# A change to a kernel

A Trainium2 kernel in raw Bass. Each change is traced through the code before it is run; then its result is given, and at the end why.

## The inputs

From the reference program:

~~~python
D_MODEL = 1024
BATCH = 1
SEQ = 1024
DEPTH = 1
N_MEM = 256
D_MIX = D_MODEL
RET_WIDTH = D_MIX // 2
RET_HEADS = 4
RET_HEAD_DIM = RET_WIDTH // RET_HEADS
POOL_WIDTH = D_MIX - RET_WIDTH
POOL_WINDOWS = (2, 4, 8, 16)
POOL_GROUP = POOL_WIDTH // len(POOL_WINDOWS)
IN_COLS = 4 * RET_WIDTH + POOL_WIDTH
CHUNK = 128
ROPE_BASE = 10000.0
XA_HEADS = 4
XA_HEAD_DIM = D_MODEL // XA_HEADS
D_FF = ((8 * D_MODEL // 3 + 255) // 256) * 256
CONV_WIDTH = 3
EPS = 1e-6
DEPTH_2 = 2
N_A_LAYERS = DEPTH_2 // 2
N_B_LAYERS = DEPTH_2 - N_A_LAYERS
HEAD_DIM = 128
GDN_HEADS = D_MODEL // HEAD_DIM
GDN_DK = HEAD_DIM
GDN_DV = HEAD_DIM
GDN_WIDTH = GDN_HEADS * HEAD_DIM
CONV_K = 4
CHUNK_2 = 64
FOX_HEADS = D_MODEL // HEAD_DIM
FOX_WIDTH = FOX_HEADS * HEAD_DIM
Q_BLOCK = 128
_drawn_inputs = setup_inputs
def setup_inputs(seed=0):
    out = dict(first_inputs(seed))
    for name, value in second_inputs(seed + 1).items():
        if name != "x":
            out[name + "_2"] = value
    return out
def setup_inputs(seed=0):
    import zlib
    import numpy as np
    out = dict(_drawn_inputs(seed))
    spreads = {}
    factors = {'ret_gn_g': 5.262,
     'xa_norm_g': 8.0,
     'mem_norm_g': 8.0,
     'ffn_norm_g': 3.037,
     'ffn_conv_b': 6.038,
     'kv_k_norm_2': 3.038,
     'fox_q_norm_2': 4.098}
    for name, (base, spread) in spreads.items():
        noise = np.random.default_rng([zlib.crc32(name.encode()), seed]).standard_normal(out[name].shape)
        drawn = base * np.exp(spread * noise) if base else spread * noise
        out[name] = __import__('jax').numpy.asarray(drawn.astype(out[name].dtype))
    for name, factor in factors.items():
        out[name] = (out[name] * factor).astype(out[name].dtype)
    return out
~~~

## The kernel

This version passes the check below. Parts that the changes do not touch are left out, as marked.

~~~python
import math
from contextlib import ExitStack
import numpy as np
import concourse.bass as bass
from concourse import mybir
F32 = mybir.dt.float32
F32R = mybir.dt.float32r
I32 = mybir.dt.int32
ALU = mybir.AluOpType
ACT = mybir.ActivationFunctionType
AX_X = mybir.AxisListType.X
P = 128
S = 1024
D = 1024
KT = D // P
HALF = 512
NB = S // P
EPS = 1e-6
N_MEM = 256
RET_HEADS, RET_DH = 4, 128
XA_HEADS, XA_DH = 4, 256
POOL_WINDOWS = (16, 8, 4, 2)
# ... lines 23 to 27 left out
FOX_HEADS, FOX_D = 8, 128
CONV_K = 4
LEVELS = (16, 32, 64)
BLK = 16
MASKED = 1e30
T_RET = 0
T_WOUT = T_RET + 4 * RET_HEADS + len(POOL_WINDOWS)
# ... lines 35 to 39 left out
T_XO = T_XQ + KT
T_FF = T_XO + KT
T_GDN = T_FF + 2 * PAIRS + 2 * FF_STEPS
# ... lines 43 to 47 left out
EV_XQ = EV_MEM + 2 * KT
EV_FF = EV_XQ + KT
# ... lines 50 to 74 left out
CONST_COLS = _n
N_AB = 2 * GDN_HEADS
N_SMALL = N_AB + FOX_HEADS
# ... lines 78 to 82 left out
def shape_constants():
    i = np.arange(P)
    row, col = i[:, None], i[None, :]
# ... lines 86 to 96 left out
def build(nc, w_stream, x_t, mem_t, positions, vecs, rows, small_w, pool_w, consts, x_spill, c_rows, out):
    ctx = ExitStack()
    with ctx:
        def sb(name, shape, dt=F32):
            return ctx.enter_context(nc.sbuf_tensor(name, shape, dt))
        def sem(name):
            return ctx.enter_context(nc.semaphore(name))
        raw = [sb(f"w_raw{i}", [P, KT, P]) for i in range(2)]
        whi = [sb(f"w_hi{i}", [P, KT, P], F32R) for i in range(2)]
        wlo = [sb(f"w_lo{i}", [P, KT, P], F32R) for i in range(2)]
        const = sb("const", [P, CONST_COLS])
        vec = sb("vec", [P, VEC_COLS])
        row = sb("row", [P, N_SMALL])
        poolw = sb("poolw", [P, 4, P])
        small_raw = sb("small_raw", [P, KT, N_SMALL])
# ... lines 112 to 122 left out
        hhi = sb("h_hi", [P, KT, S], F32R)
        hlo = sb("h_lo", [P, KT, S], F32R)
        xres = sb("xres", [P, KT, S])
        H = sb("head", [P, 4, S])
        N = sb("norm", [P, 4, S])
        with nc.sbuf_tensor("yt", [P, KT, S], F32) as yt:
# ... lines 129 to 167 left out
        POOL_U, POOL_B = [X[:, 5 * S + i * W_POOL:5 * S + (i + 1) * W_POOL] for i in range(2)]
        POOL_C, POOLED = Nf[:, 0:W_POOL], Nf[:, W_POOL:W_POOL + S]
        FP = S + 2
        gp = [ctx.enter_context(nc.psum_tensor(f"gemm{i}", [P, S], F32)) for i in range(2)]
# ... lines 172 to 176 left out
        def vc(name, i):
            return vec[:, VEC_AT[name] + i:VEC_AT[name] + i + 1]
# ... lines 179 to 186 left out
        vec_loaded, const_loaded = sem("vec_loaded"), sem("const_loaded")
# ... lines 188 to 190 left out
        w_gained, w_hi_done, w_split = sem("w_gained"), sem("w_hi_done"), sem("w_split")
        small_step, small_split = sem("small_step"), sem("small_split")
        eps_set = sem("eps_set")
        pe_slot = sem("pe_slot")
        tile_out, tile_added = sem("tile_out"), sem("tile_added")
        sq_ready, sq_added = sem("sq_ready"), sem("sq_added")
# ... lines 197 to 200 left out
        h_hi_done, h_lo_done = sem("h_hi_done"), sem("h_lo_done")
# ... lines 202 to 243 left out
        NMIX, NMEM, NXA, NFF, NFIN, NGDN, NGP, NFOX, NFP = range(9)
        S_MIX, S_FF, S_GDN, S_GP, S_FOX, S_FP = range(6)
        W_MIX, W_FF, W_GDN, W_FIN, W_GP, W_FOX, W_FP = range(7)
        HMIX, HRET, HMEM, HXA, HXO, HFF, HGDN, HGO, HFOX, HFO = range(10)
# ... lines 248 to 278 left out
        GDN_TILE = (1, 0, 2, 3)
# ... lines 280 to 283 left out
        def _(sp):
            for t in range(2):
                sp.dma_start(raw[t][:, :, :], w_stream[t]).then_inc(w_loaded[t], 16)
                if t == 0:
                    for k in range(KT):
                        sp.dma_start(xres[:, k, :], x_t[k]).then_inc(x_loaded[k], 16)
            def load_pair(i):
                for t in range(2):
                    sp.wait_ge(w_split, 2 * i + t - 1)
# ... lines 293 to 297 left out
            for n in range(T_FOX - T_GDN):
                t, src = T_GDN + n, T_GDN + n
                if t < T_GO:
                    src = T_GDN + n // 4 * 4 + GDN_TILE[n % 4]
                sp.wait_ge(w_split, t - 1)
                sp.dma_start(raw[t % 2][:, :, :], w_stream[src]).then_inc(w_loaded[t % 2], 16)
# ... lines 304 to 334 left out
                    sp.dma_start(chunks(TT), whole(tt_plane)).then_inc(tt_in, 16)
            with sp.Fori(T_FOX // 2, T_END // 2) as i:
                load_pair(i)
        @block.gpsimd
        def _(pool):
            nc.gpsimd.memset(unit_col[:, :], 1.0).then_inc(eps_set, 1)
# ... lines 341 to 349 stand in the diff
                nc.gpsimd.tensor_tensor(whi[s][:, :, :], raw[s][:, :, :], unit, ALU.mult).then_inc(w_hi_done, 1)
                pool.wait_ge(w_hi_done, t + 1)
# ... lines 352 to 359 stand in the diff
            gain = vec[:, VEC_AT["kv_g"]:VEC_AT["kv_g"] + KT].rearrange("p (k a) -> p k a", a=1)
            nc.gpsimd.tensor_tensor(fcols, fcols, gain.broadcast_to([P, KT, FOX]), ALU.mult).then_inc(small_step, 1)
            pool.wait_ge(small_step, 1)
            nc.gpsimd.tensor_copy(small_hi[:, :, :], small_raw[:, :, :]).then_inc(small_step, 1)
            pool.wait_ge(small_step, 2)
            nc.gpsimd.tensor_tensor(small_lo[:, :, :], small_raw[:, :, :], small_hi[:, :, :].bitcast(F32),
                                    ALU.subtract).then_inc(small_split, 1)
            with pool.Fori(1, T_FOX // 2) as i:
                for s in range(2):
                    pool.wait_ge(pe_slot, 2 * i + s - 1)
                    split_slot(2 * i + s, s, i + 1)
            def fox_slot(i, j):
# ... lines 372 to 374 left out
                nc.gpsimd.tensor_tensor(raw[s][:, :, :], raw[s][:, :, :], gain.broadcast_to([P, KT, P]),
                                        ALU.mult).then_inc(w_gained, 1)
                pool.wait_ge(w_gained, 4 * i + (j + 1))
                pool.wait_ge(pe_slot, 4 * i + (t - 1))
                nc.gpsimd.tensor_tensor(whi[s][:, :, :], raw[s][:, :, :], unit, ALU.mult).then_inc(w_hi_done, 1)
                pool.wait_ge(w_hi_done, 4 * i + (t + 1))
                nc.gpsimd.tensor_tensor(wlo[s][:, :, :], raw[s][:, :, :], whi[s][:, :, :].bitcast(F32),
                                        ALU.subtract).then_inc(w_split, 1)
            def add_y(n, signal, tiles):
                for k in range(tiles):
                    pool.wait_ge(post_scaled, KT * n + k + 1)
                    nc.gpsimd.tensor_tensor(xres[:, k, :], xres[:, k, :], yt[:, k, :], ALU.add).then_inc(signal, 1)
# ... lines 387 to 393 left out
            with pool.Fori(T_FO // 2, T_END // 2) as i:
                for s in range(2):
                    pool.wait_ge(pe_slot, 2 * i + s - 1)
                    split_slot(2 * i + s, s, i + 1)
            add_y(1, out_ready, OUT_POOL)
        @block.tensor
        def _(pe):
            mm = nc.tensor.matmul
            def dot3(dst, w_hi, w_lo, a_hi, a_lo, first, last):
                mm(dst, w_hi, a_hi, start=first, stop=False)
                mm(dst, w_hi, a_lo, start=False, stop=False)
                return mm(dst, w_lo, a_hi, start=False, stop=last)
            def gemm_tile(t, b, a_hi, a_lo, width, fresh=None, among=None, s0=0):
                pe.wait_ge(w_split, t + 1)
                for k in range(KT):
                    if fresh is not None:
                        pe.wait_ge(h_lo_done, KT * fresh + k + 1)
                    for c in range(0, width, HALF):
                        w = min(HALF, width)
                        last = dot3(gp[b][:, c:c + w], whi[b][:, k, :], wlo[b][:, k, :],
                                    a_hi[:, k, c:c + w], a_lo[:, k, c:c + w], k == 0, k == KT - 1)
                        if k == KT - 1 and c + w == width:
# ... lines 416 to 421 stand in the diff
                    pe.wait_ge(w_split, t0 + m + 1)
                pe.wait_ge(h_lo_done, KT * prod + k + 1)
                dot3(gp[m][:, c:c + HALF], whi[m][:, k, :], wlo[m][:, k, :], hhi[:, k, c:c + HALF], hlo[:, k, c:c + HALF],
                     k == 0, False)
            def last_groups(t0, prod, m, n_k=KT - 1):
                for k in range(n_k, KT):
                    pe.wait_ge(h_lo_done, KT * prod + k + 1)
                    for c in range(0, S, HALF):
                        last = dot3(gp[m][:, c:c + HALF], whi[m][:, k, :], wlo[m][:, k, :], hhi[:, k, c:c + HALF],
                                    hlo[:, k, c:c + HALF], False, k == KT - 1)
                last.then_inc(pe_slot, 1)
            def part_groups(t0, prod, order, ev, lo, hi):
                for i in range(lo, hi):
                    slab, c = i // 2, i % 2 * HALF
                    (m, k), b = order[slab], slab // KT % 2
                    if c == 0:
                        if slab % KT == 0:
                            pe.wait_ge(w_split, t0 + slab // KT + 1)
                        if k == 0 and m >= 2:
                            pe.wait_ge(tile_out, ev + m - 1)
                        pe.wait_ge(h_lo_done, KT * prod + k + 1)
                    last = dot3(gp[m % 2][:, c:c + HALF], whi[b][:, slab % KT, :], wlo[b][:, slab % KT, :],
                                hhi[:, k, c:c + HALF], hlo[:, k, c:c + HALF], k == 0, k == KT - 2 and m < PART)
                    if c and slab % KT == KT - 1:
                        last.then_inc(pe_slot, 1)
                    if c and k == KT - 2 and m < PART:
                        last.then_inc(share_mm, 1)
            def last_shares(t0, prod, ev, n):
                pe.wait_ge(w_split, t0 + KT)
                pe.wait_ge(h_lo_done, KT * (prod + 1))
                for f, m in enumerate(FINAL):
                    if 2 <= f < 4:
                        pe.wait_ge(tile_out, ev + PART + f - 1)
                    if f >= 4:
                        pe.wait_ge(share_added, PART * n + f - 3)
                    for c in range(0, S, HALF):
                        last = dot3(gp[m % 2][:, c:c + HALF], whi[1][:, f, :], wlo[1][:, f, :], hhi[:, KT - 1, c:c + HALF],
                                    hlo[:, KT - 1, c:c + HALF], m < PART, True)
                    last.then_inc(pe_slot if f == KT - 1 else share_mm, 1)
# ... lines 461 to 468 left out
            def norm_sum(j, width=S):
                pe.wait_ge(sq_added, KT * (j + 1))
                src = N[:, 2, :] if j != NMEM else H[:, 1, 0:N_MEM]
# ... lines 472 to 484 left out
            def ret_head(g, s):
                q, k = yt[:, g, :], H[:, g % 2, :]
                if s == 0:
# ... lines 488 to 491 left out
                    pe.wait_ge(tile_out, 4 * g + 3)
# ... lines 493 to 517 left out
            def pool_product(j):
                pe.wait_ge(pool_in, j + 1)
                if j:
                    pe.wait_ge(pool_y, j)
                for c in range(0, S, HALF):
                    last = mm(pa[:, c:c + HALF], poolw[:, j, :], POOLED[:, c:c + HALF], start=True, stop=True)
# ... lines 524 to 534 stand in the diff
                        pe.wait_ge(wide_out, 1)
                    if w:
                        ret_head(w - 1, s)
                    if w == RET and s in (28, 44, 60):
                        pool_product(s // 16 - 1)
# ... lines 540 to 552 stand in the diff
                t = T_WOUT + i
                if i >= 2:
                    kind_out, m_out = MIX_OUT[i - 2]
                    if kind_out == "x":
# ... lines 557 to 564 stand in the diff
                    norm_sum(NMEM, N_MEM)
            def xa_scores_of(g, f):
                u = 2 * g + f
                if u:
                    pe.wait_ge(xa_y, u)
                else:
                    pe.wait_ge(mem_v, 2)
                pe.wait_ge(tile_out, EV_XQ + 2 * g + 2)
# ... lines 573 to 594 left out
            def xa_among(w):
                def at(s):
                    if w == 0 and s == 14:
                        pe.wait_ge(sq_added, KT * (NXA + 1))
                        token_sums(pa[:, 0:NB], H[:, 0, :]).then_inc(norm_mm, 1)
                    if w == 0 and s == 18:
                        pe.wait_ge(norm_root, NXA + 1)
                        pe.wait_ge(tile_out, EV_MEM + 2 * KT)
# ... lines 603 to 615 left out
            for w in range(XA_HEADS + 1):
                among = xa_among(w)
                if w < XA_HEADS:
                    for j in range(2):
                        t = T_XQ + 2 * w + j
                        pe.wait_ge(tile_out, EV_XQ + 2 * w + j - 1)
                        gemm_tile(t, t % 2, hhi, hlo, S, HXA if w == j == 0 else None, among, 16 * j)
                else:
                    pe.wait_ge(tile_out, EV_XQ + KT)
                    for s in range(32):
                        among(s)
                        if s < XO_EARLY:
                            early_group(T_XO, HXO, s, KT - 2)
            for m in range(KT):
# ... lines 630 to 634 left out
                else:
                    gemm_tile(t, t % 2, hhi, hlo, S)
            def up_at(i):
                for q in range(4):
                    pe.wait_ge(tile_out, 4 * i + (EV_FF + q - 1))
                    gemm_tile(6 * i + (T_FF - 2 + q), q % 2, hhi, hlo, S)
            def down_at(i, b, t0):
                for a in range(2):
                    t = t0 + a
                    pe.wait_ge(w_split, t + 1)
                    for q in range(4):
# ... lines 646 to 649 left out
                            pe.wait_ge(down_ev, 8 * i + (m - 1))
                        for k in range(2):
                            for c in range(2):
                                last = dot3(ps[m % 2][:, c * HALF:(c + 1) * HALF], whi[a][:, 2 * q + k, :], wlo[a][:, 2 * q + k, :],
                                            act_hi[:, 2 * b + k, c * HALF:(c + 1) * HALF],
# ... lines 655 to 669 stand in the diff
            up_at(2)
            down_at(1, 1, T_FF + 14)
            with pe.Fori(1, FF_STEPS // 2) as r:
                for b in range(2):
                    up_at(2 * r + b + 1)
                    down_at(2 * r + b, b, 12 * r + (6 * b + T_FF + 8))
            down_at(FF_STEPS - 1, (FF_STEPS - 1) % 2, T_GDN - 2)
            pe.wait_ge(down_ev, 8 * FF_STEPS)
            def narrow(c0, c1, done):
                pe.wait_ge(small_split, 1)
                for k in range(KT):
                    for c in range(0, S, HALF):
                        last = dot3(pa[0:c1 - c0, c:c + HALF], small_hi[:, k, c0:c1], small_lo[:, k, c0:c1],
                                    hhi[:, k, c:c + HALF], hlo[:, k, c:c + HALF], k == 0, k == KT - 1)
                last.then_inc(done, 1)
            def narrow_turn(w, src, done):
                for n in range(NB):
                    last = nc.tensor.transpose(pb[:, n * w:(n + 1) * w], ck(src[0:w, :], n), ident[0:w, 0:w])
                last.then_inc(done, 1)
            def gdn_start(s):
                if s == 30:
                    pe.wait_ge(sq_added, KT * (NGDN + 1))
# ... lines 692 to 836 left out
            for w in range(GDN + 1):
                among = gdn_among(w)
                if w < GDN:
                    for j in range(4):
                        t = T_GDN + 4 * w + j
                        pe.wait_ge(tile_out, EV_GDN + 4 * w + j - 1)
                        gemm_tile(t, t % 2, hhi, hlo, S, HGDN if w == j == 0 else None, among, 16 * j)
                else:
                    pe.wait_ge(tile_out, EV_GO)
# ... lines 846 to 851 left out
            pe.wait_ge(sq_added, KT * (NGP + 1))
# ... lines 853 to 855 left out
            def fox_start(s):
                if s == 30:
                    pe.wait_ge(sq_added, KT * (NFOX + 1))
# ... lines 859 to 902 left out
            def fox_among(w):
                g, h = w - 1, w
                def at(s):
# ... lines 906 to 929 left out
                    if s == 53:
                        pe.wait_ge(tile_out, EV_FOX + 4 * h + 3)
# ... lines 932 to 940 left out
            for w in range(FOX + 1):
                among = fox_among(w)
                if w < FOX:
                    for j in range(4):
                        t = T_FOX + 4 * w + j
                        pe.wait_ge(tile_out, EV_FOX + 4 * w + j - 1)
                        gemm_tile(t, t % 2, hhi, hlo, S, HFOX if w == j == 0 else None, among, 16 * j)
                else:
                    pe.wait_ge(tile_out, EV_FO)
# ... lines 950 to 953 left out
            pe.wait_ge(sq_added, KT * (NFP + 1))
# ... lines 955 to 958 left out
        def _(act):
# ... lines 960 to 966 left out
            def square(j, k, src):
                n = KT * j + k
                if n >= 2:
                    act.wait_ge(sq_added, n - 1)
                A(squares(j, k), src, ACT.Square).then_inc(sq_ready, 1)
            def root(j, width=S):
                act.wait_ge(norm_mm, j + 1)
                dst = N[:, 3, :] if j != NMEM else H[:, 1, N_MEM:2 * N_MEM]
                A(dst, pa[:, 0:width], ACT.Sqrt, bias=eps[:, 0:1], scale=1.0 / D).then_inc(norm_root, 1)
            def hi_parts(p, srcs, dst, waits=None, free=None):
                for k in range(KT):
                    if k == 0 and free is not None:
                        act.wait_ge(pe_slot, free)
                    if waits is not None:
                        act.wait_ge(waits[0], waits[1] + k)
                    A(dst[:, k, :], srcs(k), ACT.Copy).then_inc(h_hi_done, 1)
            def evac(t, ev, dst, b, func=ACT.Copy, width=S):
                act.wait_ge(pe_slot, t + 1)
                A(dst, gp[b][:, 0:width], func).then_inc(tile_out, 1)
            def part_out(order, lo, hi, n):
                for m in parts_done(order, lo, hi):
                    act.wait_ge(share_mm, (PART + KT - 1) * n + m + 1)
                    A(yt[:, m, :], gp[m % 2][:, :], ACT.Copy).then_inc(tile_out, 1)
            def shares_out(ev, n, norm):
                for f, m in enumerate(FINAL):
                    if f < 2:
                        act.wait_ge(share_mm, (PART + KT - 1) * n + PART + f + 1)
                        A(yt[:, m, :], gp[m % 2][:, :], ACT.Copy).then_inc(tile_out, 1)
                        act.wait_ge(tile_out, ev + PART + f + 1)
# ... lines 996 to 1000 left out
            act.wait_ge(eps_set, 2)
            act.wait_ge(vec_loaded, 16)
            for k in range(KT):
                act.wait_ge(x_loaded[k], 16)
                A(hhi[:, k, :], xres[:, k, :], ACT.Copy, scale=vc("mix_g", k)).then_inc(h_hi_done, 1)
            for k in range(KT):
# ... lines 1007 to 1012 stand in the diff
                    dst = (yt[:, h, :], H[:, h % 2, :])[j]
                    act.wait_ge(pe_slot, t + 1)
                    if h:
                        act.wait_ge(roped, 2 * (h - 1) + j + 1)
                    if j == 1 and h >= 2:
                        act.wait_ge(ret_scores, h - 1)
                    A(dst, gp[t % 2][:, :], ACT.Copy)
                    A(SWAPPED[j][0:64, :], gp[t % 2][64:P, :], ACT.Copy)
                    A(SWAPPED[j][64:P, :], gp[t % 2][0:64, :], ACT.Copy).then_inc(tile_out, 1)
                elif j == 2:
# ... lines 1023 to 1025 left out
                else:
                    act.wait_ge(tile_out, t + 1)
                    A(H[:, 2 + h % 2, :], H[:, 2 + h % 2, :], ACT.Silu).then_inc(z_gate, 1)
            def pool_scaled(j):
                act.wait_ge(pool_mm, j + 1)
                act.wait_ge(roped, 2 * RET)
                A(yt[:, 4 + j, :], pa, ACT.Copy, scale=vc("pool_scale", j)).then_inc(pool_y, 1)
            for w in range(RET + 1):
                g, h = w - 1, w
# ... lines 1035 to 1044 stand in the diff
                        act.wait_ge(angles, 1)
                        A(SIN[0:64, :], SIN[0:64, :], ACT.Sin, scale=-1.0)
                        A(SIN[64:P, :], SIN[64:P, :], ACT.Sin)
                        A(COS, COS, ACT.Sin).then_inc(rope_tab, 1)
                    if w == RET and s in (28, 44, 60):
                        pool_scaled(s // 16 - 1)
                    if g < 0:
                        continue
# ... lines 1053 to 1069 left out
            for k in range(KT):
                if k == 0:
                    act.wait_ge(pe_slot, T_WOUT)
# ... lines 1073 to 1078 left out
                A(hhi[:, k, :], yt[:, k, :], ACT.Copy).then_inc(h_hi_done, 1)
            act.wait_ge(h_lo_done, KT * (HRET + 1))
            act.dma_start(memx[:, :, :], mem_t).then_inc(mem_loaded, 16)
            for k in range(KT):
                act.dma_start(xres[:, k, :], x_t[k]).then_inc(x_loaded[k], 16)
# ... lines 1084 to 1088 left out
            def hi_gained(k):
                A(hhi[:, k, :], xres[:, k, :], ACT.Copy, scale=vc("xa_g", k)).then_inc(h_hi_done, 1)
            w_last = MIX_OUT.index(("x", KT - 1))
            for i, (kind, m) in enumerate(MIX_OUT):
# ... lines 1093 to 1095 left out
                else:
                    if i > w_last:
                        act.wait_ge(pe_slot, T_WOUT + w_last + 1)
                        for k in range(2 * (i - w_last - 1), 2 * (i - w_last)):
                            hi_gained(k)
                    dst = Nf[:, m * N_MEM:(m + 1) * N_MEM] if m < KT else \
                        H[:, 2:4, :].rearrange("p a (k m) -> p (a k) m", m=N_MEM)[:, m - KT, :]
                    evac(T_WOUT + i, 0, dst, (T_WOUT + i) % 2, ACT.Copy, N_MEM)
            def hi_y(k):
                if k == 0:
                    act.wait_ge(pe_slot, T_XO)
                act.wait_ge(xa_y, 2 * (k // 2) + 2)
                A(hhi[:, k, :], yt[:, k, :], ACT.Copy).then_inc(h_hi_done, 1)
# ... lines 1109 to 1147 left out
            for m in range(KT):
                if m == KT - 1:
                    act.wait_ge(pe_slot, T_FF)
                    for k in range(KT):
                        if k == KT - 1:
                            act.wait_ge(tile_added, 2 * KT)
                        A(hhi[:, k, :], xres[:, k, :], ACT.Copy, scale=vc("ffn_g", k)).then_inc(h_hi_done, 1)
                act.wait_ge(tile_added, KT + m + 1)
                square(NFF, m, xres[:, m, :])
            act.wait_ge(norm_mm, NFF + 1)
# ... lines 1158 to 1160 left out
            def up(i, b):
                for j in range(2):
                    act.wait_ge(ff_conv, 4 * i + (2 * j + 1))
                    A(H[:, 2 * j, :], H[:, 2 * j, :], ACT.Silu).then_inc(ff_gate, 1)
                    if j == 0 and not (isinstance(i, int) and i < 2):
                        act.wait_ge(pe_slot, 6 * i + (T_FF - 2))
# ... lines 1167 to 1175 left out
            for k in range(KT):
                act.wait_ge(down_ev, 8 * (FF_STEPS - 1) + k + 1)
                if k == 0:
                    act.wait_ge(pe_slot, T_GDN - 2)
                A(hhi[:, k, :], xres[:, k, :], ACT.Copy, scale=both_g[:, k:k + 1]).then_inc(h_hi_done, 1)
                act.dma_start(x_spill[k], xres[:, k, :]).then_inc(spilled, 16)
            for k in range(KT):
                square(NFIN, k, xres[:, k, :])
            for k in range(KT):
                n = KT * NGDN + k
                act.wait_ge(sq_added, n - 1)
                A(N[:, k % 2, :], xres[:, k, :], ACT.Square, scale=vc("final_g", k)).then_inc(sq_ready, 1)
# ... lines 1188 to 1219 left out
            def gdn_tile(h, j):
                n = 3 * h + j
                act.wait_ge(tile_out, EV_GDN + 4 * h + j + 1)
# ... lines 1223 to 1231 left out
                A(gdn_dst(h, j), (GP0, GP1)[n % 2][:, 3:3 + S], ACT.Copy,
                  scale=vc("gdn_w", (3 * 3 + GDN_TILE[j]) * GDN + h)).then_inc(gd_tap3, 1)
            def hi_y(k):
                if k == 0:
                    act.wait_ge(pe_slot, T_GO)
                act.wait_ge(y_done, Y_GDN + k + 1)
                A(hhi[:, k, :], yt[:, k, :], ACT.Copy).then_inc(h_hi_done, 1)
# ... lines 1239 to 1330 left out
            act.wait_ge(h_lo_done, KT * (HGO + 1))
            act.wait_ge(spilled, 16 * KT)
            for k in range(KT):
                act.dma_start(xres[:, k, :], x_spill[k]).then_inc(x_loaded[k], 16)
# ... lines 1335 to 1339 left out
            for k in range(KT):
                act.wait_ge(tile_added, 2 * KT + k + 1)
                if k == 0:
                    act.wait_ge(pe_slot, T_FOX)
                A(hhi[:, k, :], xres[:, k, :], ACT.Copy).then_inc(h_hi_done, 1)
                act.dma_start(x_spill[k], xres[:, k, :]).then_inc(spilled, 16)
# ... lines 1346 to 1350 left out
            def hi_y(k):
                if k == 0:
                    act.wait_ge(pe_slot, T_FO)
                act.wait_ge(fx_y, 2 * k + 2)
                A(hhi[:, k, :], yt[:, k, :], ACT.Copy).then_inc(h_hi_done, 1)
# ... lines 1356 to 1368 left out
            for w in range(FOX + 1):
                g, h = w - 1, w
                for s in range(65):
# ... lines 1372 to 1381 left out
                    if h < FOX and s == 50:
# ... lines 1383 to 1386 left out
                        act.dma_start(X4(1), c_rows[h:h + 1].rearrange("a n t -> a (n t)").broadcast_to([P, S])).then_inc(rows_moved, 16)
                    if h < FOX and s in (16, 32, 48, 64):
# ... lines 1389 to 1402 left out
                        else:
                            act.wait_ge(tile_out, EV_FOX + 4 * h + 4)
                            A(H[:, 2 + h % 2, :], H[:, 2 + h % 2, :], ACT.Silu).then_inc(z_gate, 1)
                        if j < 2:
                            act.wait_ge(tile_out, EV_FOX + 4 * h + j + 1)
# ... lines 1408 to 1429 left out
            act.wait_ge(h_lo_done, KT * (HFO + 1))
            act.wait_ge(spilled, 2 * 16 * KT)
            for k in range(KT):
                act.dma_start(xres[:, k, :], x_spill[k]).then_inc(x_loaded[k], 16)
            shares_out(EV_FO, 1, NFP)
            tokens_root(NFP, R_TMP)
            for k in range(KT):
# ... lines 1437 to 1440 left out
                act.dma_start(out[k], xres[:, k, :]).then_inc(stored, 16)
            act.wait_ge(stored, 16 * KT)
        @block.vector
        def _(dve):
# ... lines 1445 to 1451 left out
            def add_square(j, k):
                n = KT * j + k
                wide = j != NMEM
                ssq = H[:, 0, :] if j == NXA else N[:, 2, :] if wide else H[:, 1, 0:N_MEM]
                src = squares(j, k)
                dve.wait_ge(sq_ready, n + 1)
                if k == 0:
                    if j:
                        dve.wait_ge(norm_mm, j)
                    V.tensor_copy(ssq, src).then_inc(sq_added, 1)
                else:
                    dve.wait_ge(sq_added, n)
                    V.tensor_tensor(ssq, ssq, src, ALU.add).then_inc(sq_added, 1)
# ... lines 1465 to 1469 left out
            def lo_part(p, k, src, dst_hi, dst_lo):
                dve.wait_ge(h_hi_done, KT * p + k + 1)
                V.tensor_tensor(dst_lo[:, k, :], src, dst_hi[:, k, :].bitcast(F32), ALU.subtract).then_inc(h_lo_done, 1)
            def norm_to_h(j, p, c, src, gain, dst_hi, dst_lo):
# ... lines 1474 to 1478 left out
                for k in range(KT):
                    if k >= 2:
                        dve.wait_ge(h_lo_done, KT * p + k - 1)
                    if gain is None:
                        V.tensor_tensor(t(k), src(k), r, ALU.mult).then_inc(norm_scaled, 1)
                    else:
                        V.scalar_tensor_tensor(t(k), src(k), vc(gain, k), r, ALU.mult, ALU.mult).then_inc(norm_scaled, 1)
                    if k:
                        lo_part(p, k - 1, t(k - 1), dst_hi, dst_lo)
                lo_part(p, KT - 1, t(KT - 1), dst_hi, dst_lo)
            def xt(k):
                return xres[:, k, :]
# ... lines 1491 to 1496 stand in the diff
            done(V.tensor_scalar(yt[:, 5, :], yt[:, 5, :], vc("inv_freq", 0), None, ALU.mult))
            settle()
            for dst, shift in ((SIN, 0.0), (COS, 0.25)):
                done(V.tensor_scalar(yt[:, 4, :], yt[:, 5, :], 1.0 / (2 * math.pi), shift, ALU.mult, ALU.add))
                settle()
                done(V.tensor_scalar(yt[:, 4, :], yt[:, 4, :], ROUND_MAGIC, ROUND_MAGIC, ALU.add, ALU.subtract))
                settle()
                done(V.scalar_tensor_tensor(dst, yt[:, 4, :], -TWO_PI_HI, yt[:, 5, :], ALU.mult, ALU.add))
                settle()
                for part in (TWO_PI_MID, TWO_PI_LO):
                    done(V.scalar_tensor_tensor(dst, yt[:, 4, :], -part, dst, ALU.mult, ALU.add))
                    settle()
                done(V.tensor_scalar(dst, dst, shift * 2 * math.pi, math.pi, ALU.add, ALU.min))
                settle()
                if shift:
# ... lines 1512 to 1523 stand in the diff
            dve.wait_ge(const_loaded, 64)
            dve.wait_ge(rope_tab, 1)
            dve.wait_ge(wide_out, 1)
            for table in (SIN, COS):
                done(V.tensor_tensor(table, table, WIDE_MIX, ALU.mult))
            settle()
            def rope(h, j):
                x = (yt[:, h, :], H[:, h % 2, :])[j]
                scale = (1.0, RET_DH ** -0.5)[j]
                dve.wait_ge(tile_out, 4 * h + j + 1)
# ... lines 1534 to 1542 left out
            def ret_head(g, s):
# ... lines 1544 to 1566 left out
                if s == 19:
                    y = yt[:, g, :]
                    dve.wait_ge(y_wide, g + 1)
                    done(V.scalar_tensor_tensor(y, y, vc("gn_g", g), pb, ALU.mult, ALU.mult))
                    dve.wait_ge(z_gate, g + 1)
                    settle()
                    V.tensor_tensor(y, y, H[:, 2 + g % 2, :], ALU.mult).then_inc(y_done, 1)
            def pool(j, win):
                t, W = T_RET + 4 * RET + j, W_POOL
                dve.wait_ge(pe_slot, t + 1)
# ... lines 1577 to 1582 stand in the diff
                    done(V.tensor_tensor(dst[:, PAD:], src[:, PAD:], src[:, PAD - step:W - step], ALU.add))
                    settle()
                    src, dst = dst, (POOL_C if dst is POOL_B else POOL_B)
                    step *= 2
                if j:
                    dve.wait_ge(pool_mm, j)
                else:
                    dve.wait_ge(y_sums, RET)
                done(V.scalar_tensor_tensor(POOLED[:, PAD:], src[:, 2 * PAD:], 1.0 / win, POOL_U[:, 2 * PAD:], ALU.mult, ALU.subtract))
                done(V.tensor_tensor(POOLED[:, 0:PAD], src[:, PAD:2 * PAD], cn("pool_rcnt", j, PAD), ALU.mult))
                settle()
                V.tensor_tensor(POOLED[:, 0:PAD], POOLED[:, 0:PAD], POOL_U[:, PAD:2 * PAD], ALU.subtract).then_inc(pool_in, 1)
            for w in range(RET + 1):
                g, h = w - 1, w
                for s in range(69):
# ... lines 1598 to 1601 left out
                    if h < RET and s == 64:
                        t = T_RET + 4 * h + 3
                        dve.wait_ge(pe_slot, t + 1)
                        dve.wait_ge(tile_out, t)
                        if h >= 2:
                            dve.wait_ge(y_done, h - 1)
                        V.tensor_tensor(H[:, 2 + h % 2, :], gp[t % 2][:, :], WIDE_MIX, ALU.mult).then_inc(tile_out, 1)
                    if w == RET and s == 13:
                        dve.wait_ge(ret_out, RET)
                        dve.wait_ge(roped, 2 * RET)
                        V.memset(POOL_U[:, 0:PAD], 0.0)
                        V.memset(POOL_B[:, 0:PAD], 0.0)
                        V.memset(POOL_C[:, 0:PAD], 0.0).then_inc(pads_zero, 1)
# ... lines 1615 to 1621 stand in the diff
            def add_x(i, m):
                dve.wait_ge(pe_slot, T_WOUT + i + 1)
                dve.wait_ge(x_loaded[m], 32)
                V.tensor_tensor(xres[:, m, :], gp[(T_WOUT + i) % 2][:, :], xres[:, m, :], ALU.add).then_inc(tile_added, 1)
            for m in range(2):
                add_x(m, m)
            norm_to_h(NMEM, HMEM, KT, lambda k: memx[:, k, :], "mem_g", mem_hi, mem_lo)
            dve.wait_ge(h_lo_done, KT * (HMEM + 1))
            add_square(NXA, 0)
            for i, (kind, m) in enumerate(MIX_OUT):
                if kind == "x" and m >= 2:
                    add_x(i, m)
                    add_square(NXA, m - 1)
            for k in range(KT):
                dve.wait_ge(h_hi_done, KT * HXA + k + 1)
                V.scalar_tensor_tensor(hlo[:, k, :], xres[:, k, :], vc("xa_g", k), hhi[:, k, :].bitcast(F32), ALU.mult,
                                       ALU.subtract).then_inc(h_lo_done, 1)
            add_square(NXA, KT - 1)
# ... lines 1640 to 1644 left out
            for w in range(XA_HEADS + 1):
                for s in range(32):
                    if w == XA_HEADS and 1 <= s < KT - 1:
                        lo_part(HXO, s - 1, yt[:, s - 1, :], hhi, hlo)
# ... lines 1649 to 1656 left out
                    if w and s % 16 == 3:
# ... lines 1658 to 1660 left out
                        p3 = H[:, 2, :].rearrange("p (q m) -> p q m", m=N_MEM)
                        r3 = stat[:, 8:12].rearrange("p (q a) -> p q a", a=1).broadcast_to([P, 4, N_MEM])
                        V.tensor_tensor(p3, p3, r3, ALU.mult).then_inc(xa_probs, 1)
            for k in range(KT - 2, KT):
                lo_part(HXO, k, yt[:, k, :], hhi, hlo)
# ... lines 1666 to 1675 stand in the diff
            add_square(NFF, KT - 1)
            dve.wait_ge(norm_root, NFF + 1)
            V.reciprocal(R_H, R_H).then_inc(norm_rstd, 1)
            dve.wait_ge(sq_added, KT * (NFF + 1))
            V.memset(Nf[:, 0:2], 0.0)
            V.memset(Nf[:, FP:FP + 2], 0.0).then_inc(pads_zero, 1)
            def conv(i, j, v, cols, t_down=None):
# ... lines 1683 to 1686 left out
                if isinstance(i, int) and i == 0:
                    dve.wait_ge(pe_slot, T_FF + q + 1)
# ... lines 1689 to 1692 left out
                else:
                    dve.wait_ge(pe_slot, 6 * i + (T_FF + q - 1))
                    dve.wait_ge(ff_conv, 4 * i + (q - 1))
                V.tensor_tensor(a[:, 2:2 + S], gp[v][:, :], WIDE_FF, ALU.mult).then_inc(tile_out, 1)
                dve.wait_ge(tile_out, 4 * i + (EV_FF + q + 1))
# ... lines 1698 to 1700 left out
                if t_down is not None:
# ... lines 1702 to 1704 left out
                if t_down is not None:
# ... lines 1706 to 1712 left out
            def act_low(i, b, j):
                dve.wait_ge(act_hi_done, 2 * i + (j + 1))
                V.tensor_tensor(act_lo[:, 2 * b + j, :], H[:, 2 * j, :], act_hi[:, 2 * b + j, :].bitcast(F32),
                                ALU.subtract).then_inc(act_lo_done, 1)
            def down_add(i, t0, m):
                a, q = m // 4, m % 4
                if q == 3:
                    dve.wait_ge(pe_slot, t0 + (a + 1))
                else:
                    dve.wait_ge(down_mm, 6 * i + (3 * a + q + 1))
                V.tensor_tensor(xres[:, m, :], ps[m % 2][:, :], xres[:, m, :], ALU.add).then_inc(down_ev, 1)
# ... lines 1724 to 1753 left out
            dve.wait_ge(tile_out, EV_GDN)
# ... lines 1755 to 1757 left out
            def lo_gained(k):
                dve.wait_ge(h_hi_done, KT * HGDN + k + 1)
                V.scalar_tensor_tensor(hlo[:, k, :], xres[:, k, :], both_g[:, k:k + 1], hhi[:, k, :].bitcast(F32), ALU.mult,
                                       ALU.subtract).then_inc(h_lo_done, 1)
# ... lines 1762 to 1766 left out
            for j, ssq in ((NFIN, N[:, 2, :]), (NGDN, N[:, 3, :])):
                for k in range(KT):
                    n = KT * j + k
                    dve.wait_ge(sq_ready, n + 1)
                    dve.wait_ge(sq_added, n)
                    if k:
                        V.tensor_tensor(ssq, ssq, N[:, k % 2, :], ALU.add).then_inc(sq_added, 1)
                    else:
                        V.tensor_copy(ssq, N[:, k % 2, :]).then_inc(sq_added, 1)
# ... lines 1776 to 1806 left out
            def gdn_decays():
                dve.wait_ge(gc_out, 1)
                V.tensor_tensor(tiny[:, 9, :], tiny[:, 8, :], tiny[:, 7, :], ALU.subtract).then_inc(gc_diff, 1)
# ... lines 1810 to 1822 left out
            def gdn_tile(h, j):
                t, n = T_GDN + 4 * h + j, 3 * h + j
                dve.wait_ge(pe_slot, t + 1)
                if h == j == 0:
                    dve.wait_ge(wide_out, 3)
                dst = (GP0, GP1)[n % 2][:, 3:3 + S] if j < 3 else H[:, 2 + h % 2, :]
                settle()
                V.tensor_tensor(dst, gp[t % 2][:, :], WIDE_GDN, ALU.mult).then_inc(tile_out, 1)
# ... lines 1831 to 1841 left out
            def sub(ap, b, r, c):
                x = 2 * b * (BLK + 1)
                n = BLK // (2 * b)
                rows = ap[:, 0:n * x].rearrange("p (a x) -> p a x", x=x)[:, :, 0:2 * b * BLK]
# ... lines 1846 to 1940 left out
            def gdn_back(g, w, s):
# ... lines 1942 to 1996 left out
                if s == min(at + 15, 63):
                    o = yt[:, g, :]
                    dve.wait_ge(y_wide, Y_GDN + g + 1)
                    V.scalar_tensor_tensor(o, o, vc("o_g", 0), pb, ALU.mult, ALU.mult).then_inc(go_used, 1)
# ... lines 2001 to 2024 left out
            def add_shares(t0, ev, n, norm):
                for f, m in enumerate(FINAL):
                    if f >= 2:
                        if f < KT - 1:
                            dve.wait_ge(share_mm, (PART + KT - 1) * n + PART + f + 1)
                        else:
                            dve.wait_ge(pe_slot, t0 + KT)
                        dve.wait_ge(tile_out, ev + m + 1)
                        V.tensor_tensor(yt[:, m, :], yt[:, m, :], gp[m % 2][:, :], ALU.add).then_inc(share_added, 1)
# ... lines 2034 to 2039 left out
            def post_scale(k, gain, reload):
                dve.wait_ge(x_loaded[k], reload)
                V.scalar_tensor_tensor(yt[:, k, :], yt[:, k, :], vc(gain, k), pa, ALU.mult, ALU.mult).then_inc(post_scaled, 1)
# ... lines 2043 to 2064 left out
            def fox_gates():
# ... lines 2066 to 2072 left out
                V.scalar_tensor_tensor(tiny[:, 11, :], tiny[:, 2, :], 0.0, tiny[:, 3, :], ALU.min, ALU.subtract).then_inc(gates_ready, 1)
# ... lines 2074 to 2114 left out
            for w in range(FOX + 1):
                g, h = w - 1, w
                for s in range(65):
# ... lines 2118 to 2123 left out
                    if h < FOX and s == 64:
                        t = T_FOX + 4 * h + 3
                        dve.wait_ge(pe_slot, t + 1)
                        dve.wait_ge(tile_out, EV_FOX + 4 * h + 3)
                        if h == 0:
                            dve.wait_ge(wide_out, 4)
                        V.tensor_tensor(H[:, 2 + h % 2, :], gp[t % 2][:, :], WIDE_FOX, ALU.mult).then_inc(tile_out, 1)
# ... lines 2131 to 2234 left out
~~~

## The check

Each version is built for the chip and then run in the instruction-level simulator with its race detector on. The run must end, and the outputs must be finite and agree with the reference within bounds. A version can fail by a data race, a semaphore race, a deadlock, NaN or inf, wrong values, a read of memory that it has not written, or a refusal by the build. The simulator fills memory that was never written with NaN and refuses most reads of bytes that still belong to an earlier tile.

## Change 1, to the kernel above

~~~diff
--- before.py
+++ after.py
@@ -341,9 +341,6 @@
             nc.gpsimd.memset(eps[:, :], EPS).then_inc(eps_set, 1)
             pool.dma_start(vec[:, :], vecs).then_inc(vec_loaded, 16)
             pool.dma_start(H[:, 3, :].bitcast(I32), positions.broadcast_to([P, S])).then_inc(pos_loaded, 16)
-            for dst, src in ((const[:, :], consts), (row[:, :], rows.broadcast_to([P, N_SMALL])),
-                             (small_raw[:, :, :], small_w), (poolw[:, :, :], pool_w)):
-                pool.dma_start(dst, src).then_inc(const_loaded, 16)
             unit = unit_col[:, 0:1].rearrange("p (a b) -> p a b", a=1).broadcast_to([P, KT, P])
             def split_slot(t, s, turn):
                 pool.wait_ge(w_loaded[s], 16 * turn)
@@ -352,8 +349,11 @@
                 nc.gpsimd.tensor_tensor(wlo[s][:, :, :], raw[s][:, :, :], whi[s][:, :, :].bitcast(F32),
                                         ALU.subtract).then_inc(w_split, 1)
             pool.wait_ge(eps_set, 2)
-            for s in range(2):
-                split_slot(s, s, 1)
+            split_slot(0, 0, 1)
+            for dst, src in ((const[:, :], consts), (row[:, :], rows.broadcast_to([P, N_SMALL])),
+                             (small_raw[:, :, :], small_w), (poolw[:, :, :], pool_w)):
+                pool.dma_start(dst, src).then_inc(const_loaded, 16)
+            split_slot(1, 1, 1)
             pool.wait_ge(vec_loaded, 16)
             pool.wait_ge(const_loaded, 64)
             fcols = small_raw[:, :, N_AB:N_SMALL]
@@ -416,6 +416,20 @@
                             last.then_inc(pe_slot, 1)
                         if among is not None:
                             among(s0 + 2 * k + c // HALF)
+            def gemm_pair(t, a_hi, a_lo, fresh, among=None):
+                for k in range(KT):
+                    pe.wait_ge(h_lo_done, KT * fresh + k + 1)
+                    for b in range(2):
+                        if k == 0:
+                            pe.wait_ge(w_split, t + b + 1)
+                        for c in range(2):
+                            at = slice(c * HALF, (c + 1) * HALF)
+                            last = dot3(gp[b][:, at], whi[b][:, k, :], wlo[b][:, k, :], a_hi[:, k, at], a_lo[:, k, at],
+                                        k == 0, k == KT - 1)
+                            if k == KT - 1 and c:
+                                last.then_inc(pe_slot, 1)
+                            if among is not None:
+                                among(4 * k + 2 * b + c)
             def early_group(t0, prod, i, n_k=KT - 1):
                 m, k, c = i // (2 * n_k), i % (2 * n_k) // 2, i % 2 * HALF
                 if k == c == 0:
@@ -524,11 +538,11 @@
                 last.then_inc(pool_mm, 1)
             def ret_among(w):
                 def at(s):
-                    if w == 0 and s == 28:
+                    if w == 0 and s == 36:
                         pe.wait_ge(const_loaded, 64)
                         pe.wait_ge(sq_added, KT * (NMIX + 1))
                         token_sums(pa[:, 0:NB], N[:, 2, :]).then_inc(norm_mm, 1)
-                    if w == 0 and s == 31:
+                    if w == 0 and s == 39:
                         pe.wait_ge(norm_rstd, S_MIX + 1)
                         spread(pa, R_H).then_inc(norm_wide, 1)
                     if w == 1 and s == 0:
@@ -540,13 +554,14 @@
                 return at
             for w in range(RET + 1):
                 among = ret_among(w)
-                for j in range(4):
+                if w == 0:
+                    gemm_pair(T_RET, hhi, hlo, HMIX, among)
+                for j in range(0 if w else 2, 4):
                     t = T_RET + 4 * w + j
-                    if t >= 2:
-                        pe.wait_ge(tile_out, t - 1)
-                    gemm_tile(t, t % 2, hhi, hlo, S, HMIX if t == 0 else None, among, 16 * j)
+                    pe.wait_ge(tile_out, t - 1)
+                    gemm_tile(t, t % 2, hhi, hlo, S, None, among, 16 * j)
             def pool_last(s):
-                if s == 2 * (KT - 1) - 1:
+                if s == 19:
                     pool_product(3)
             pe.wait_ge(tile_out, T_WOUT)
             for i, (kind, m) in enumerate(MIX_OUT):
@@ -557,8 +572,12 @@
                         pe.wait_ge(tile_added, m_out + 1)
                     else:
                         pe.wait_ge(tile_out, EV_MEM + m_out + 1)
-                if kind == "x":
-                    gemm_tile(t, t % 2, hhi, hlo, S, HRET if i == 0 else None, pool_last if i == 0 else None)
+                if i == 0:
+                    gemm_pair(T_WOUT, hhi, hlo, HRET, pool_last)
+                elif i == 1:
+                    continue
+                elif kind == "x":
+                    gemm_tile(t, t % 2, hhi, hlo, S)
                 else:
                     gemm_tile(t, t % 2, mem_hi, mem_lo, N_MEM, HMEM if m == 0 else None)
                 if i == 2:
@@ -655,15 +674,17 @@
                                             act_lo[:, 2 * b + k, c * HALF:(c + 1) * HALF], k == 0, k == 1)
                         last.then_inc(pe_slot if q == 3 else down_mm, 1)
             pe.wait_ge(tile_added, 2 * KT)
-            for q in range(4):
-                if q >= 2:
-                    pe.wait_ge(tile_out, EV_FF + q - 1)
-                gemm_tile(T_FF + q, q % 2, hhi, hlo, S, HFF if q == 0 else None)
-                if q == 1:
+            def ff_start(s):
+                if s == 25:
                     pe.wait_ge(sq_added, KT * (NFF + 1))
                     token_sums(pa[:, 0:NB], N[:, 2, :]).then_inc(norm_mm, 1)
+                if s == 28:
                     pe.wait_ge(norm_rstd, S_FF + 1)
                     spread(pa, R_H).then_inc(norm_wide, 1)
+            gemm_pair(T_FF, hhi, hlo, HFF, ff_start)
+            for q in range(2, 4):
+                pe.wait_ge(tile_out, EV_FF + q - 1)
+                gemm_tile(T_FF + q, q % 2, hhi, hlo, S)
             pe.wait_ge(wide_out, 2)
             up_at(1)
             down_at(0, 0, T_FF + 8)
@@ -1007,6 +1028,7 @@
                 square(NMIX, k, xres[:, k, :])
             act.wait_ge(const_loaded, 64)
             act.wait_ge(h_lo_done, KT * (HMIX + 1))
+            act.wait_ge(sq_added, KT * (NMIX + 1))
             def ret_tile(h, j):
                 t = T_RET + 4 * h + j
                 if j < 2:
@@ -1035,10 +1057,10 @@
                 for s in range(65):
                     if h < RET and s in (16, 32, 48, 64):
                         ret_tile(h, s // 16 - 1)
-                    if w == 0 and s == 28:
+                    if w == 0 and s == 36:
                         act.wait_ge(norm_mm, NMIX + 1)
                         A(R_H, pa[:, 0:NB], ACT.Sqrt, bias=eps[:, 0:1], scale=1.0 / D).then_inc(norm_root, 1)
-                    if w == 0 and s == 31:
+                    if w == 0 and s == 39:
                         act.wait_ge(norm_wide, W_MIX + 1)
                         A(WIDE_MIX, pa, ACT.Copy).then_inc(wide_out, 1)
                     if w == 0 and s == 40:
@@ -1491,6 +1513,12 @@
             dve.wait_ge(vec_loaded, 16)
             def by_token(ap, r):
                 return r.rearrange("p (n a) -> p n a", a=1).broadcast_to([P, NB, ap.shape[-1]])
+            for k in range(KT):
+                dve.wait_ge(h_hi_done, KT * HMIX + k + 1)
+                V.scalar_tensor_tensor(hlo[:, k, :], xres[:, k, :], vc("mix_g", k), hhi[:, k, :].bitcast(F32), ALU.mult,
+                                       ALU.subtract).then_inc(h_lo_done, 1)
+            for k in range(KT):
+                add_square(NMIX, k)
             dve.wait_ge(pos_loaded, 16)
             done(V.tensor_copy(yt[:, 5, :], H[:, 3, :].bitcast(I32)))
             settle()
@@ -1512,12 +1540,6 @@
                     V.tensor_scalar(dst, dst, -math.pi, None, ALU.max).then_inc(angles, 1)
                 else:
                     done(V.tensor_scalar(dst, dst, -math.pi, None, ALU.max))
-                    for k in range(KT):
-                        dve.wait_ge(h_hi_done, KT * HMIX + k + 1)
-                        V.scalar_tensor_tensor(hlo[:, k, :], xres[:, k, :], vc("mix_g", k), hhi[:, k, :].bitcast(F32), ALU.mult,
-                                               ALU.subtract).then_inc(h_lo_done, 1)
-                    for k in range(KT):
-                        add_square(NMIX, k)
                     dve.wait_ge(norm_root, NMIX + 1)
                     V.reciprocal(R_H, R_H).then_inc(norm_rstd, 1)
                     settle()
@@ -1577,6 +1599,9 @@
                 if j:
                     dve.wait_ge(pool_in, j)
                 V.tensor_tensor(POOL_U[:, PAD:], gp[t % 2][:, :], WIDE_MIX, ALU.mult).then_inc(tile_out, 1)
+                if j == 3:
+                    for k in range(4):
+                        lo_part(HRET, k, yt[:, k, :], hhi, hlo)
                 dve.wait_ge(tile_out, t + 1)
                 src, dst, step = POOL_U, POOL_B, 1
                 while step < win:
@@ -1615,7 +1640,7 @@
                         dve.wait_ge(pads_zero, 1)
                     if w == RET and s in (20, 36, 52, 68):
                         pool(s // 16 - 1, POOL_WINDOWS[s // 16 - 1])
-            for k in range(KT):
+            for k in range(4, KT):
                 lo_part(HRET, k, yt[:, k, :], hhi, hlo)
             for k in range(KT):
                 add_square(NMEM, k)
@@ -1666,10 +1691,12 @@
             for m in range(KT):
                 dve.wait_ge(pe_slot, T_XO + m + 1)
                 V.tensor_tensor(xres[:, m, :], gp[m % 2][:, :], xres[:, m, :], ALU.add).then_inc(tile_added, 1)
-                if m:
+                if 0 < m < KT - 1:
                     add_square(NFF, m - 1)
             dve.wait_ge(tile_added, 2 * KT)
             for k in range(KT):
+                if k == KT - 1:
+                    add_square(NFF, KT - 2)
                 dve.wait_ge(h_hi_done, KT * HFF + k + 1)
                 V.scalar_tensor_tensor(hlo[:, k, :], xres[:, k, :], vc("ffn_g", k), hhi[:, k, :].bitcast(F32), ALU.mult,
                                        ALU.subtract).then_inc(h_lo_done, 1)
~~~

### Trace

1. Hunks in order.
   - GpSimd: the four `const_loaded` DMAs now follow `split_slot(0, 0, 1)`.
   - PE: `gemm_pair` is new, using gp[0..1], whi/wlo[0..1], `h_lo_done`, `w_split`, `pe_slot`.
   - PE `ret_among`: token sums move from s=28 to 36, spread from 31 to 39. Tiles 0 and 1 become a pair.
   - PE `pool_last`: fires at s=19. Tiles T_WOUT and T_WOUT+1 become a pair.
   - PE FF: first two up tiles become a pair, with norm sums at s=25 and 28.
   - ACT: one added wait on `sq_added`; root and wide move to 36 and 39.
   - DVE: HMIX low parts and NMIX squares move before the angle work; four HRET low parts move into `pool(3)`; `add_square(NFF, 6)` moves.

2. GpSimd. `split_slot(0,0,1)` uses raw[0], `unit_col` and `w_loaded[0]`, with `eps_set` 2 waited before it. It reads none of const, row, small_raw or poolw. The DMAs still add 4×16 = 64, and `pool.wait_ge(const_loaded, 64)` still precedes the read of `fcols`. SP issues weight loads without any const wait, so no cycle forms.

3. `gemm_pair` banks. gp[b] is [P, 1024] fp32, 4 KiB, which is two banks; each `at` is one 512-column bank. Four groups are open at once, in four banks. Does a `start` clear a neighbour's bits? The Trainium skill's PSUM page limits the clear to the 2 KiB bank of the output, so the groups do not disturb each other. `among` writes pa, another tensor. `pe_slot` rises at k=7, c=1 for b=0 and then b=1: t+1, t+2, the old values in the old order.

4. Can the pair starve for weights? It needs `w_split` t+2 before either tile ends. Splitting tile t+1 waits `pe_slot >= (t+1)-1 = t`, meaning all tiles before the pair. For T_WOUT = 0+16+4 = 20, tile 21 needs `pe_slot` 20, already reached. SP's load of tile 21 waits `w_split >= 20`, also reached. Parity: 20 is even, and T_FF tiles already used `q % 2`, so b matches the slot. Tiles 0 and 1 are split at startup.

5. Are both gp buffers free at a pair? Tile 0: nothing has been written. T_WOUT: `pe.wait_ge(tile_out, T_WOUT)` covers tiles 18 and 19. T_FF: `tile_added` 2·KT covers all eight XO tiles. Later, tile 2 waits `tile_out` 1 and tile 3 waits 2, as before; FF tiles 2 and 3 wait EV_FF+1 and EV_FF+2.

6. Start of the mixer. DVE now runs `lo_part`-like instructions for k=0..7 from `h_hi_done` (ACT, after x and vec loads), then the eight `add_square`s. ACT's squares wait `sq_added >= n-1`, at most 6 for n=7, which DVE supplies. ACT then waits `h_lo_done` 8 and `sq_added` 8, both from DVE instructions that depend only on ACT work already issued.
   PE runs the pair, `pe_slot` 2. ACT evacuates tile 0 at s=16 and tile 1 at s=32. PE enters tile 2 with `tile_out` 1 and at s=36 makes `norm_mm` 1; ACT at s=36 takes the root; DVE, after the sine angles, inverts it (`norm_rstd`); PE at s=39 spreads; ACT at s=39 copies WIDE_MIX, then waits `angles` at s=40. ACT's tile 2 evacuation at s=48 comes later. No cycle appears.

7. Does the reordering expose scratch? ACT's `ret_tile(0,0)` and `(0,1)` now overlap the sine pass, which uses H[:,3], yt[:,4], yt[:,5] and SIN.
   - ACT writes yt[:,0], H[:,0] and `SWAPPED`. In the old order the cosine pass, using yt[:,4] and yt[:,5], had no order against either evacuation, and SIN was already live then. So those three cannot coincide with `SWAPPED` in a version that passed the race detector.
   - SIN was filled before the squares and survived them, so its new time after them is harmless. The old version also had ACT's first two squares unordered against yt[:,4].
   - H[:,3] later holds the gate of heads 1 and 3 while `SWAPPED` is reused, so sharing is implausible. The definition is left out.

8. A narrower suspicion: tile 1 formerly ended after the token sums at s=28, so its evacuation followed the PE read of N[:,2,:]. Now it precedes s=36. H[:,0] is not N. The squares buffers are covered by the new `act.wait_ge(sq_added, KT * (NMIX + 1))`. Only `SWAPPED[1]` lying in N[:,2,:] would break it. `SWAPPED[0]` was written after tile 0, unordered with those sums, so it does not lie there. The location of `SWAPPED[1]` is left out; this remains a residual risk, not a finding.

9. `pool(3)` at s=68. DVE has waited `pe_slot` 20, so PE's reads of the old hlo are over before `lo_part(HRET, 0..3)` writes. Those wait `h_hi_done` 8·HRET+1..4. Could ACT withhold these until `pool_in` 4, which DVE raises later? Formerly `pool_product(3)` fired at s=13, after `h_lo_done` for k=0..6, so ACT's high parts 0..6 could not depend on the last pool product. They need head outputs and `pool_y` 1..3. ACT's `pool_scaled(2)` needs pool product 2, made from DVE's `pool(2)` at s=52, earlier. A dependence on `pool_in` 4 directly is not in the printed lines. DVE proceeds.

10. PE at T_WOUT: s=19 means k=4, b=1, c=1, after the wait for k=4's low part. DVE gives k=4 after `pool(3)` ends; that needs ACT's high part 4, from `pool_y` 1. Then `pool_product(3)` gets `pool_in` 4 and `pool_y` 3. Part 7 then follows `pool_y` 4, and PE waits for it only at k=7. The chain is acyclic. `h_lo_done` reaches the full count only after k=4..7, following all POOL reads, so ACT's xres reload stays ordered.

11. The `continue` at i=1: the pair has issued tile 21 on gp[1], and DVE's `add_x(m, m)` for m=0,1 shows both are x tiles. `norm_sum(NMEM)` at i=2 remains; its pa write follows `pool_y` 4 through `h_lo_done`.

12. FF. DVE adds squares 0..5 in m=1..6, low parts 0..6, square 6, low part 7, square 7. ACT issues square 6 at m=6 (needs squares through 4) and square 7 after all high parts (needs `sq_added` 8·NFF+6, squares 0..5). Both are met. PE s=25 (k=6) waits all squares; DVE reaches them without any PE result. At s=28 the spread waits `norm_rstd`, so ACT's root read of pa is over. WIDE_FF is then available before tile 2 waits for conv output.

13. Forecast. Every counted chain closes, no PSUM bank is shared between open groups, and semaphore increments keep one producer order. The riskiest access is the earlier evacuation of tile 1 against the NMIX squares, guarded by the added `sq_added` wait; the unseen place of `SWAPPED[1]` is the remaining doubt, which would show as a race. The version is expected to pass.

Verdict before the run: it passes the check (chance of passing: 81 in 100).

### Result

The version passed the check. It also gave the right result on a Trainium2 chip.

## Why change 1 passed

A near version failed with a data race:

~~~text
RaceCondition: Single-core race (core 0)
WRITE(xres) without proper synchronization with prior op READ(xres) which is Activation instruction #15, but this WRITE is only synchronized with Activation instructions through #14.
Prior Instruction I-12888 : ACT Activation wait:S[sq_added]>=5 out=[dt.float32@norm_set:[[4096, 128], [1, 1024]]] in=[dt.float32@xres_set+6144:[[8192, 128], [1, 1024]], 0, 1, 0] func=ActivationFunctionType.Square  update:S[sq_ready]++1
Current Instruction I-12898 : ACT Activation out=[dt.float32@xres_set+6144:[[8192, 64], [1, 1024]]] in=[dt.float32@gemm1_set+65536:[[1024, 64], [1, 1024]], 0, 1, 0] func=ActivationFunctionType.Copy 
~~~

From that version to this one:

~~~diff
--- before.py
+++ after.py
@@ -1028,4 +1028,6 @@
                 square(NMIX, k, xres[:, k, :])
             act.wait_ge(const_loaded, 64)
+            act.wait_ge(h_lo_done, KT * (HMIX + 1))
+            act.wait_ge(sq_added, KT * (NMIX + 1))
             def ret_tile(h, j):
                 t = T_RET + 4 * h + j
~~~

The easiest place to break is ACT's evacuation of tile 1. In the old order the token sums, behind `pe.wait_ge(sq_added, KT * (NMIX + 1))`, ran at s=28, inside tile 1. The `pe_slot` increment that ACT awaits therefore already followed all eight squares. Now `gemm_pair` ends both tiles by s=31 and the sums come at s=36, so `pe_slot` 2 no longer carries that order.

The near version's message shows what lay exposed. Instruction I-12898 copies from `gemm1_set+65536` (an offset of 64 rows of 1024 elements, so gp[1][64:P]) into `xres_set+6144`, which is slab 6. That fits `A(SWAPPED[j][0:64, :], gp[t % 2][64:P, :], ACT.Copy)` with j=1. I-12888 is the square of the same slab, with wait `sq_added` >= 5 for n=6. The last square waits for 6, which proves only squares 0 to 5 finished.

The added `act.wait_ge(sq_added, KT * (NMIX + 1))` waits for 8. DVE adds a square only after `sq_ready`, so 8 implies that every ACT square has finished. `act.wait_ge(h_lo_done, KT * (HMIX + 1))` likewise orders DVE's reads of xres; the near version lacked both. The rule, that issue order on ACT does not order its accesses, comes from the message here.

The trace in hindsight. The forecast was right. Steps 8 and 13 decided it: they picked the earlier evacuation of tile 1 and the added `sq_added` wait. The memory at risk was named only in part.

Step 8 is incomplete: "Only `SWAPPED[1]` lying in N[:,2,:] would break it" holds only because the added wait covers xres as well. The message puts that copy in xres slab 6, which ACT's own square reads, and the near version, which lacked the wait, broke there. The step credited the wait with covering the squares' buffers, not their xres source.

Step 7 is false where it says that the old cosine pass "had no order against either evacuation". DVE entered that pass only after `dve.wait_ge(norm_root, NMIX + 1)`, and ACT issued that root at s=28, after the evacuation of tile 0 at s=16; only tile 1's evacuation was unordered against it.

The residual doubt over `SWAPPED[1]` is settled by the message and the pass. The place of `SWAPPED[0]` is still not printed. Steps 7 and 8 rested on the left-out `SWAPPED`, step 3 on the left-out `pa`, and step 9 on ACT waits not printed.

To carry over. When a reduction that waited for all squares is moved later than a tile's `pe_slot` increment, check what the evacuation behind that increment overwrites. Include the sources that the same engine's own earlier instructions read, and look for a wait that proves the last of them finished.
